# A change to a kernel

A Trainium2 kernel in raw Bass. Each change is traced through the code before it is run; then its result is given, and at the end why.

## The inputs

From the reference program:

~~~python
D_MODEL = 1024
BATCH = 1
SEQ = 256
DEPTH = 2
HEAD_DIM = 64
ROPE_THETA = 10000.0
NORM_EPS = 1e-6
NEG_INF = -1e30
D_FF = 4 * D_MODEL
Q_BLOCK = 128
MAX_POS_OFFSET = 4096
MLA_HEADS = 8
MLA_Q_RANK = 384
MLA_KV_RANK = 256
MLA_NOPE = 64
MLA_ROPE = 32
MLA_V = 64
DIL_CONFIGS = ((128, 1), (512, 4), (2048, 16))
DIL_GROUPS = len(DIL_CONFIGS)
DIL_HEADS = 4
DIFF_HEADS = 4
DIFF_DIM = 64
MOBA_HEADS = 8
MOBA_BLOCK = 256
MOBA_TOPK = 3
MOBA_Q_CHUNK = 32
N_EVEN = (DEPTH + 1) // 2
N_ODD = DEPTH // 2
EVEN_IN = MLA_Q_RANK + MLA_KV_RANK + MLA_ROPE + 3 * DIL_GROUPS * DIL_HEADS * HEAD_DIM
EVEN_OUT = MLA_HEADS * MLA_V + DIL_HEADS * HEAD_DIM
ODD_IN = 3 * DIFF_HEADS * 2 * DIFF_DIM + 3 * MOBA_HEADS * HEAD_DIM
ODD_OUT = DIFF_HEADS * 2 * DIFF_DIM + MOBA_HEADS * HEAD_DIM
GRID_W = 64
CTX_LEN = 256
N_EVEN_2 = (DEPTH + 1) // 2
N_ODD_2 = DEPTH // 2
C_HYENA = D_MODEL // 2
C_NA = D_MODEL - C_HYENA
NA_HEAD_DIM = 32
NA_HEADS = C_NA // NA_HEAD_DIM
NA_WIN_R = 8
def setup_inputs(seed=0):
    out = dict(first_inputs(seed))
    for name, value in second_inputs(seed + 1).items():
        if name != "x":
            out[name + "_2"] = value
    return out
def setup_inputs(seed=0):
    import zlib
    import numpy as np
    out = dict(_drawn_inputs(seed))
    spreads = {}
    factors = {'mla_q_lat_norm': 3.303,
     'mla_q_norm': 2.969,
     'mla_k_norm': 2.714,
     'dil_q_norm': 4.504,
     'dil_k_norm': 3.349,
     'diff_k_norm': 4.126,
     'moba_q_norm': 3.867,
     'moba_k_norm': 4.651,
     'hy_short_b_2': 2.991,
     'hy_f_freq_2': 4.273,
     'na_rpb_2': 8.479,
     'final_g_2': 8.3,
     'b_router_2': 2.951}
    for name, (base, spread) in spreads.items():
        noise = np.random.default_rng([zlib.crc32(name.encode()), seed]).standard_normal(out[name].shape)
        drawn = base * np.exp(spread * noise) if base else spread * noise
        out[name] = __import__('jax').numpy.asarray(drawn.astype(out[name].dtype))
    for name, factor in factors.items():
        out[name] = (out[name] * factor).astype(out[name].dtype)
    return out
~~~

## The kernel

This version passes the check below. Parts that the changes do not touch are left out, as marked.

~~~python
from contextlib import ExitStack
import numpy as np
import concourse.bass as bass
from concourse import mybir
F32 = mybir.dt.float32
I32 = mybir.dt.int32
ALU = mybir.AluOpType
ACT = mybir.ActivationFunctionType
X_AXIS = mybir.AxisListType.X
D = 1024
EPS = 1e-6
NEG = -1e30
SLOT = 4096
NSLOT = 4
TWO_PI = 6.283185307179586
MAGIC = 12582912.0
class Queue:
    def __init__(self, eng, sem, chain):
        self.eng, self.sem, self.chain = eng, sem, chain
        self.count = 0
        self.seen = {}
        self.last = None
    def need(self, tokens):
        for t in tokens:
            if t is None:
                continue
            if isinstance(t, list):
                self.need(t)
                continue
            sem, value = t
            if self.seen.get(id(sem), 0) < value:
                self.seen[id(sem)] = value
                self.eng.wait_ge(sem, value)
    def op(self, fn, *after, inc=True):
        if self.chain:
            self.need([self.last])
        self.need(after)
        ins = fn(self.eng)
        if inc:
            self.count += 1
            ins.then_inc(self.sem, 1)
            self.last = (self.sem, self.count)
        return self.last
    def dma(self, out, in_, sem, total, *after):
        self.need(after)
        self.eng.dma_start(out, in_).then_inc(sem, 16)
        return (sem, total)
class Buf:
    def __init__(self, ap):
        self.ap = ap
        self.free = []
# ... lines 52 to 77 left out
    def rows(time, which):
        fr = np.arange(256)[None, :]
        w = 2 * np.pi * ((time[:, None] * fr) % 512) / 512
        if which == "re":
            return np.cos(w)
        im = -np.sin(w)
        if which == "im":
            im[:, 0] = np.cos(np.pi * time)
        if which == "im0":
            im[:, 0] = 0.0
        return im
# ... lines 89 to 107 left out
def lay(inputs):
    rpb = np.asarray(inputs["na_rpb_2"])[0]
    r, c = np.arange(256) // 64, np.arange(256) % 64
    start = np.clip(c - 8, 0, 48)
    ok = (c[None, :] >= start[:, None]) & (c[None, :] < start[:, None] + 16)
    ri = r[None, :] - r[:, None] + 7
    ci = np.clip(c[None, :] - c[:, None] + 15, 0, 30)
    bias = np.where(ok[None], rpb[:, ri, ci], np.float32(NEG))
    w = np.asarray(inputs["w_router_2"])[0]
    return {"na_bias": np.ascontiguousarray(bias.transpose(1, 0, 2).reshape(256, 4096)),
            "router": np.ascontiguousarray(w.reshape(8, 128, 8).transpose(1, 0, 2).reshape(128, 64)),
            **pack_tables_2()}
def build(nc, a, dbg=None):
    ctx = ExitStack()
    with ctx:
        _build(nc, a, ctx, dbg or {})
def _build(nc, a, ctx, dbg):
    sbuf = ctx.enter_context(nc.sbuf_tensor("sbuf", [128, 52900], F32))
    psum = ctx.enter_context(nc.psum_tensor("psum", [128, 4096], F32))
    sem = lambda name: ctx.enter_context(nc.semaphore(name))
    S = Queue(nc.sync, sem("q_sp"), False)
    T = Queue(nc.tensor, sem("q_pe"), False)
    V = Queue(nc.vector, sem("q_dve"), True)
    A = Queue(nc.scalar, sem("q_act"), True)
    G = Queue(nc.gpsimd, sem("q_pool"), True)
    top = [0]
    def region(words):
        r = sbuf[:, top[0]:top[0] + words]
        top[0] += words
        return r
    def v3(ap, n):
        return ap.rearrange("p (a b) -> p a b", a=n)
    ring = [region(SLOT) for _ in range(NSLOT)]
    X = v3(region(2048), 2)
    XN = v3(region(2048), 2)
    HT = v3(region(2048), 8)
    grow_r = region(4096)
    GROW = [grow_r[:, 1024 * i:1024 * i + 1024] for i in range(4)]
    acc_r = region(2048)
    ACC = [Buf(acc_r[:, 512 * i:512 * i + 512]) for i in range(4)]
    IDENT = region(128)
    ONES = region(128)
    TRI = region(128)
    IOTA = region(128)
    MB_ = region(384)
    IB_ = region(64)
    TABS = region(1856)
    SM = region(800)
    ROWS = region(128)
    VC = region(128)
    sc = region(52900 - top[0])
    DMASK = sc[:, 0:768]
    small = [0]
    def tiny(words):
        r = SM[:, small[0]:small[0] + words]
        small[0] += words
        assert small[0] <= 800
        return r
    bank = [Buf(psum[:, 512 * i:512 * i + 512]) for i in range(8)]
    s_const, s_vec = sem("s_const"), sem("s_vec")
    n_const, n_vec = [0], [0]
    def const(dst, src):
        n_const[0] += 16
        A.dma(dst, src, s_const, n_const[0])
    SS = tiny(64)
    RS = tiny(64)
    INVF = tiny(32)
    LAM = tiny(8)
    MODC = [[tiny(8) for _ in range(4)] for _ in range(4)]
    CTXC = [tiny(8) for _ in range(2)]
    row_n = [0]
    row_zero = G.op(lambda e: e.memset(ROWS, 0.0))
    def rows_of(src, at=None):
        n, w = src.shape
        r = row_n[0] if at is None else at
        row_n[0] = r + n
        n_vec[0] += 16
        A.dma(ROWS[r:r + n, 0:w], src, s_vec, n_vec[0], row_zero)
        return VC[:, r:r + n]
# ... lines 187 to 189 left out
    CC = rows_of(fold(a["c_ctx_2"]))
    NW = [rows_of(fold(a[n][l])) for l in range(2) for n in ("norm_mix", "norm_mlp")]
    NW += [rows_of(fold(a["norm_g_2"][l, k])) for l in range(2) for k in range(2)]
    QLN = rows_of(fold(a["mla_q_lat_norm"][0]))
    KVLN = rows_of(fold(a["mla_kv_lat_norm"][0]))
    SUBLN = rows_of(fold(a["diff_subln"][0]))
    rows_of(a["positions"][0].rearrange("(k p) -> k p", p=128).bitcast(F32), 96)
    POS = VC[:, 96:98]
    FB1 = rows_of(a["hy_f_b1_2"])
    FB2 = rows_of(a["hy_f_b2_2"])
    FFREQ = rows_of(a["hy_f_freq_2"][0])
# ... lines 201 to 205 left out
    bank[0].free = [vecs]
# ... lines 207 to 222 left out
    MASKB = MB_.bitcast(BF16)
    IDB = IB_.bitcast(BF16)
    V.op(lambda e: e.tensor_copy(MASKB, DMASK), consts)
    maskb = V.op(lambda e: e.tensor_copy(IDB, IDENT))
    CAUSB = MASKB[:, 128:256]
# ... lines 228 to 230 left out
    class Tile:
        def __init__(self, i, nk, nn, ready):
            self.i, self.nk, self.nn, self.ready = i, nk, nn, ready
            self.ap = ring[i][:, 0:nk * nn].rearrange("p (k n) -> p k n", k=nk)
        def done(self, *tokens):
            ring_free[self.i] = list(tokens)
    def load(w, k0, nk, n0, nn):
        i = ring_n[0] % NSLOT
        use = ring_n[0] // NSLOT + 1
        ring_n[0] += 1
        t = Tile(i, nk, nn, (s_ring[i], 16 * use))
        src = w[k0 * 128:(k0 + nk) * 128, n0:n0 + nn].rearrange("(k p) n -> p k n", p=128)
        assert ring_free[i] is not None
        S.dma(t.ap, src, s_ring[i], 16 * use, ring_free[i])
        ring_free[i] = None
        return t
    silu1 = A.op(lambda e: e.activation(C1, C1, ACT.Silu), vecs)
    A.op(lambda e: e.activation(C2, C2, ACT.Silu), vecs)
    siluc = A.op(lambda e: e.activation(CC, CC, ACT.Silu), vecs)
    s_bias = [sem(f"s_bias{i}") for i in range(4)]
    acc_n = [0]
    grow_free = [[] for _ in range(4)]
    mod_ready = {}
    def seeded(bias):
        i = acc_n[0] % 4
        use = acc_n[0] // 4 + 1
        acc_n[0] += 1
        b = ACC[i]
        z = G.op(lambda e, b=b: e.memset(b.ap, 0.0), b.free)
        r = G.dma(b.ap[0:1, :], bias, s_bias[i], 16 * use, z)
        return b, r
    def accumulate(b, ready, t, col):
        for k in range(8):
            last = V.op(lambda e, k=k: e.scalar_tensor_tensor(
                out=b.ap, in0=t.ap[:, k, :], scalar=col[:, k:k + 1], in1=b.ap,
                op0=ALU.mult, op1=ALU.add), t.ready, ready, siluc)
        return last
    def to_columns(b, done, ps, dst, j, plus):
        for c in range(4):
            tok = T.op(lambda e: e.matmul(ps.ap[:, 128 * c:128 * c + 128], b.ap[:, 128 * c:128 * c + 128],
                                          ONES, start=True, stop=True), done, c_ones, ps.free, inc=(c == 3))
        b.free = [tok]
# ... lines 273 to 280 left out
        ps.free = [r]
        return r
    ADA = [("ada_w", "ada_b", 0), ("ada_w", "ada_b", 1), ("w_ada_2", "b_ada_2", 0), ("w_ada_2", "b_ada_2", 1)]
# ... lines 284 to 287 left out
        bias = a[bn][l:l + 1, 512 * j:512 * j + 512]
        b, ready = seeded(bias)
        done = accumulate(b, ready, t, C1 if layer < 2 else C2)
# ... lines 291 to 298 left out
        which, half = j // 2, j % 2
        b, done = accs[0]
# ... lines 301 to 316 left out
    def ada(n, upto=48):
        for _ in range(n):
            if ada_next[0] < upto:
                ada_start(*pending[ada_next[0]])
                ada_next[0] += 1
                if len(open_) > 1:
                    ada_end(*open_.pop(0), bank[7])
    def mod(layer, which):
        while len(mod_ready.get((layer, which), [])) < 2:
            if not open_:
                ada(1)
            ada_end(*open_.pop(0), bank[7])
        return mod_ready[(layer, which)]
    def rstd_of(ss, rs, n, *after):
        t = V.op(lambda e: e.tensor_scalar(ss, ss, 1.0 / n, EPS, ALU.mult, ALU.add), *after)
        t = A.op(lambda e: e.activation(ss, ss, ACT.Sqrt), t)
        return V.op(lambda e: e.reciprocal(rs, ss), t)
    def norm_rows(x, xn, d, *after):
        for b in range(2):
            t = A.op(lambda e, b=b: e.activation(xn[:, b, :], x[:, b, :], ACT.Square,
                                                 accum_out=SS[:, b:b + 1]), *after)
        t = rstd_of(SS[:, 0:2], RS[:, 0:2], d, t)
        for b in range(2):
            t = V.op(lambda e, b=b: e.tensor_scalar(xn[:, b, :], x[:, b, :], RS[:, b:b + 1], None,
                                                    ALU.mult), t)
        return t
    def turn(src, dst, nch, banks, mul, add, *after, rows=128):
        toks = []
        for c in range(0, nch, 2):
# ... lines 346 to 370 left out
    def modulated(layer, k, x_ready, ht_free, meanwhile=None):
        mod(layer, (1, 4)[k])
        t = norm_rows(X, XN, D, x_ready)
        if meanwhile:
            meanwhile()
        which = (0, 1) if k == 0 else (3, 4)
        return turn(lambda b, c: XN[:, b, 128 * c:128 * c + 128], HT, 8, [bank[0], bank[1]],
                    MODC[layer][2 * k + 1], MODC[layer][2 * k],
                    t, mod(layer, which[0]), mod(layer, which[1]), ht_free)
    evac_n = [0]
    def evacuate(out, ps, tok, *after):
        evac_n[0] += 1
        if evac_n[0] % 2:
            r = V.op(lambda e: e.tensor_copy(out, ps), tok, *after)
        else:
            r = A.op(lambda e: e.copy(out, ps), tok, *after)
        return r
    rot = [0]
    def rbank(lo=4, n=3):
        rot[0] += 1
        return bank[lo + rot[0] % n]
    def project(lhs, kc, w, n, put, after, between=None, lo=2, nb=5):
        per = SLOT // 512
        for n0 in range(0, n, 512):
# ... lines 395 to 409 left out
            if between:
                between(n0 // 512)
    def add_gated(row, mod_tok, b, n0, nn, ps, tok, tmp):
        r = V.op(lambda e: e.tensor_tensor(tmp[:, 0:nn], ps, row[:, n0:n0 + nn], ALU.mult), tok, mod_tok)
        r2 = V.op(lambda e: e.tensor_tensor(X[:, b, n0:n0 + nn], X[:, b, n0:n0 + nn], tmp[:, 0:nn],
                                            ALU.add), r)
        return r, r2
    def out_project(lhs, kc, w, layer, which, tmp, after, between=None):
        row_i = (2 * layer + (which == 5)) % 4
        row = GROW[row_i]
        for k0 in range(0, kc, 4):
# ... lines 421 to 438 left out
    TR = v3(TABS[:, 576:576 + 128], 2)
    COS = v3(TABS[:, 704:768], 2)
    SIN = v3(TABS[:, 768:832], 2)
    HALFPI = tiny(1)
    def sine(out, ang, tmp_n, tmp_r, quarter, *after):
        V.op(lambda e: e.tensor_scalar(tmp_n, ang, 1.0 / TWO_PI, 0.25 * quarter, ALU.mult, ALU.add), *after)
        V.op(lambda e: e.tensor_scalar(tmp_n, tmp_n, MAGIC, MAGIC, ALU.add, ALU.subtract))
# ... lines 446 to 459 left out
        V.op(lambda e, b=b: e.tensor_scalar(TR[:, b, 0:32], INVF, POS[:, b:b + 1], None, ALU.mult), consts)
# ... lines 461 to 465 left out
    rope = {}
    def rope_table(name, d, half, scale=None):
        w = wb[name]
        if scale:
# ... lines 470 to 472 left out
        tb = v3(TABS[:, tab_off[0]:tab_off[0] + 4 * half], 2)
# ... lines 474 to 488 left out
    def bc(ap, n, shape):
        return ap.unsqueeze(n).to_broadcast(shape)
    SQ_ = tiny(96)
    RQ_ = tiny(96)
    def stats(src, tmp, ss, *after):
        n, e_ = src.shape[1], src.shape[2]
        tv = tmp.ap[:, 0:n * e_].rearrange("p (n e) -> p n e", n=n)
        t = A.op(lambda e: e.activation(tv, src, ACT.Square), tmp.free, *after)
        t = V.op(lambda e: e.tensor_reduce(ss, tv, X_AXIS, ALU.add), t)
        tmp.free = [t]
        return t
    def rotate(E, src, rs, name, b, dr, t1, t2, *after):
        ta, tb, ready = rope[name]
        n, d = src.shape[1], src.shape[2]
# ... lines 503 to 512 left out
    ND = tiny(8)
    SUMS = tiny(8)
    def attention(jobs, P, PT, s_banks, t_banks, depth, between=None):
        n = len(jobs)
        st = [dict() for _ in jobs]
        def span(banks):
            f = bank.index(banks[0])
            return psum[:, 512 * f:512 * (f + len(banks))], [x for q in banks for x in q.free]
# ... lines 521 to 547 left out
        def two(i):
# ... lines 549 to 563 left out
            st[i]["r"] = r
        def three(i):
            j = jobs[i]
            if "pv" in j:
                toks = [st[q]["r"] for q in range(i + 1) if "r" in st[q]][-2:]
                t, r = j["pv"](toks)
                j["pt"][0].free = [t]
                if r:
                    ends.append(r)
# ... lines 573 to 582 left out
        return ends
    def head_rows(o_banks, h, per, dv, v, dst, both):
        r0 = dv * (h % per)
        ob = o_banks[(h // per) % len(o_banks)]
        def pv(pt, nkb):
            def f(toks):
                for kb in range(nkb):
                    q0 = 0 if (both or kb % 2 == 0) else 128
                    last = T.op(lambda e: e.matmul(ob.ap[r0:r0 + dv, q0:256], v(kb), pt[:, kb, q0:256],
                                                   start=(kb == 0), stop=(kb == nkb - 1)),
                                toks, ob.free, inc=(kb == nkb - 1))
                if h % per != per - 1:
                    return last, None
                r = evacuate(dst, ob.ap[:, 0:256], last)
                ob.free = [r]
                return last, r
            return f
        return pv
    def causal_jobs(qt, kt, pt, pv, after):
        out = []
        for b in range(2):
            w = 128 * (b + 1)
            out.append(dict(scores=[(qt(b), kt(w), 0, w, True, False), (IDB, CAUSB, 128 * b, 128, False, True)],
                            cols=w, blocks=[128 * k for k in range(b + 1)],
                            pt=(pt, v3(pt.ap, 2)[:, 0:b + 1, 128 * b:128 * b + 128]), after=after))
        out[1]["pv"] = pv(v3(pt.ap, 2), 2)
        return out
    hv = lambda ap, n: ap.rearrange("p (n e) -> p n e", n=n)
    dump_n = [0]
    dumps = []
    def dump(name, src, tok):
        if name in dbg:
            s_ = sem(f"s_d{len(dumps)}")
            dumps.append(S.dma(dbg[name], src, s_, 16, tok))
    ONEB = [[bank[i]] for i in range(8)]
    O = XN
    OT = HT
# ... lines 620 to 623 left out
    U = v3(sc[:, 0:6144], 2)
    KV = v3(sc[:, 6144:8192], 2)
    Q = v3(sc[:, 8192:9728], 2)
    QT = v3(sc[:, 9728:11776], 8)
    KT = v3(sc[:, 11776:13824], 8)
    QT2 = v3(sc[:, 13824:15360], 6)
    KT2 = v3(sc[:, 15360:16896], 6)
    TMP = [sc[:, 16896 + 384 * i:17280 + 384 * i] for i in range(4)]
    SQT = [Buf(sc[:, 18432 + 768 * i:19200 + 768 * i]) for i in range(2)]
    KF = U[:, :, 672:1440]
    LT = HT
# ... lines 635 to 637 left out
    lat = {}
    def put_u(b, n0, nn, ps, tok):
        r = evacuate(U[:, b, n0:n0 + nn], ps, tok)
        t_u.setdefault(n0, []).append(r)
        return r
# ... lines 643 to 664 left out
    DQ, DK, DV = 672, 672 + 768, 672 + 1536
    SD, RD = SQ_[:, 0:48], RQ_[:, 0:48]
# ... lines 667 to 678 left out
    qd, kvd = [], []
    def put_q(b, n0, nn, ps, tok):
        r = A.op(lambda e: e.copy(Q[:, b, n0:n0 + nn], ps), tok)
        qd.append(r)
        return r
    def put_kv(b, n0, nn, ps, tok):
        r = A.op(lambda e: e.copy(KV[:, b, n0:n0 + nn], ps), tok)
        kvd.append(r)
        return r
# ... lines 688 to 697 left out
    SM_, RM_ = SQ_[:, 48:80], RQ_[:, 48:80]
    SQM = [Buf(U[:, i, 0:384]) for i in range(2)]
    for x in SQM:
        x.free = [lat_turned]
    prep, mp = [], {}
    def k_parts(b, E):
        def f():
            cp = (lambda o, i, *w: A.op(lambda e: e.copy(o, i), *w)) if E is A else \
                 (lambda o, i, *w: G.op(lambda e: e.tensor_copy(o, i), *w))
            cp(hv(KF[:, b, :], 8)[:, :, 0:64], hv(KV[:, b, :], 8)[:, :, 0:64], kvd, dturned)
            mp[("kf", b)] = cp(hv(KF[:, b, :], 8)[:, :, 64:96], bc(U[:, b, 640:672], 1, [128, 8, 32]), u_done)
        return f
    def mla_stats(b, isk, h0):
        def f():
            src = (KF if isk else Q)[:, b, 96 * h0:96 * h0 + 384]
            i = 16 * b + 8 * isk + h0
            mp["s"] = stats(hv(src, 4), SQM[h0 // 4], SM_[:, i:i + 4], mp[("kf", b)], qd)
        return f
    def mla_rstd():
        mp["rs"] = rstd_of(SM_, RM_, 96, mp["s"])
    def mla_rotate(b, isk, h0):
        def f():
            src = (KF if isk else Q)[:, b, 96 * h0:96 * h0 + 384]
            i = 16 * b + 8 * isk + h0
            mp[(isk, b)] = rotate(V if b == 0 else G, hv(src, 4), RM_[:, i:i + 4], "mla_k_norm" if isk else "mla_q_norm",
                                  b, 32, TMP[2 * b], TMP[2 * b + 1], mp["rs"])
        return f
# ... lines 725 to 728 left out
    def some(i):
        for _ in range(3):
            if prep:
                prep.pop(0)()
    xnf = XN.rearrange("p a b -> p (a b)")
    P = [Buf(U[:, i, 1440:2208]) for i in range(2)]
    PT = [Buf(xnf[:, 0:1536]), Buf(sc[:, 18432:19968])]
    for x in P:
        x.free = [dturned]
    PT[0].free = [in_done]
    PT[1].free = SQT[0].free + SQT[1].free
    OB = [bank[6], bank[7]]
# ... lines 741 to 770 left out
    P = [Buf(sc[:, 16896 + 256 * i:17152 + 256 * i]) for i in range(4)]
    PT = [Buf(xnf[:, 512 * i:512 * i + 512]) for i in range(2)]
    for x in P:
        x.free = [mp[(1, 0)], mp[(1, 1)]]
    for x in PT:
        x.free = [dil_end]
# ... lines 777 to 783 left out
    xt = out_project(out_lhs, 6, a["even_w_out"][0], 0, 2, sc[:, 8192:8704], ot, between=lambda j: ada(1))
    dump("d_x0", X, xt)
    HID = v3(sc[:, 0:8192], 32)
    def mlp(l, layer, xt, tmp, upto, aside=None):
        ht = modulated(layer, 1, xt, (T.sem, T.count))
        hid = []
        tb = [Buf(tmp[:, 512 * i:512 * i + 512]) for i in range(2)]
# ... lines 791 to 815 left out
    xt = mlp(0, 0, xt, sc[:, 8192:9216], 34)
# ... lines 817 to 824 left out
    AT = [v3(sc[:, 6144 + 1024 * i:7168 + 1024 * i], 4) for i in range(4)]
    TMP = [sc[:, 10240 + 512 * i:10752 + 512 * i] for i in range(4)]
    P = [Buf(sc[:, 12288 + 256 * i:12544 + 256 * i]) for i in range(4)]
    PT = [Buf(sc[:, 13312 + 512 * i:13824 + 512 * i]) for i in range(2)]
    SQT = [Buf(sc[:, 14336 + 512 * i:14848 + 512 * i]) for i in range(2)]
    LV = sc[:, 15360:15616]
    bases = ((0, "diff_q_norm"), (512, "diff_k_norm"), (1536, "moba_q_norm"), (2048, "moba_k_norm"))
    for x in SQT:
        x.free = [(T.sem, T.count)]
    t_u = {}
    heads_ready = {}
    tt = [[] for _ in range(4)]
    def put_u1(b, n0, nn, ps, tok):
        r = evacuate(U[:, b, n0:n0 + nn], ps, tok)
        t_u.setdefault(n0, []).append(r)
        return r
    def heads(i):
        base, name = bases[i]
        ss, rs = SQ_[:, 16 * i:16 * i + 16], RQ_[:, 16 * i:16 * i + 16]
        for b in range(2):
            t = stats(hv(U[:, b, base:base + 512], 8), SQT[b], ss[:, 8 * b:8 * b + 8], t_u[base])
        t = rstd_of(ss, rs, 64, t)
        for b, E in ((0, V), (1, G)):
            heads_ready[(i, b)] = rotate(E, hv(U[:, b, base:base + 512], 8), rs[:, 8 * b:8 * b + 8], name, b, 64,
                                         TMP[2 * b], TMP[2 * b + 1], t)
    def turn_heads(i, banks):
        base = bases[i][0]
        tt[i] += turn(lambda b, c: U[:, b, base + 128 * c:base + 128 * c + 128], AT[i], 4, banks, None, None,
                      heads_ready[(i, 0)], heads_ready[(i, 1)])
# ... lines 854 to 878 left out
    SUBF = tiny(4)
# ... lines 880 to 882 left out
    def mix0(p, pa, sm, tok):
        first["p"], first["pa"] = p, pa
        first["t"] = G.op(lambda e: e.tensor_scalar(pa, pa, sm, None, ALU.mult), tok)
        return first["t"]
    def mix1(p, pa, sm, tok):
        V.op(lambda e: e.tensor_tensor(sm, sm, LAM[:, 2:3], ALU.mult), tok)
        t = V.op(lambda e: e.scalar_tensor_tensor(out=pa, in0=pa, scalar=sm, in1=first["pa"], op0=ALU.mult,
                                                  op1=ALU.add), first["t"])
        first["p"].free = [t]
        return t
    o_done = []
    def diff_pv(h, pt):
        def f(toks):
            ob = OB[h % 2]
            for b in range(2):
                for kb in range(b + 1):
                    last = T.op(lambda e: e.matmul(ob.ap[:, 128 * b:128 * b + 128], pt[:, kb, 128 * b:128 * b + 128],
                                                   U[:, kb, 1024 + 128 * h:1152 + 128 * h],
                                                   start=(kb == 0), stop=(kb == b)), toks, ob.free, t_u[1024],
                                inc=(b == 1 and kb == 1))
            r = evacuate(O[:, :, 128 * h:128 * h + 128], v3(ob.ap[:, 0:256], 2), last)
            ob.free = [r]
            o_done.append(r)
            return last, None
# ... lines 907 to 946 left out
    xt = out_project(out_lhs, 8, a["odd_w_out"][0], 1, 2, TMP[0], t1_ + t2_, between=lambda j: ada(1, 40))
    dump("d_x2", X, xt)
    VC2 = tiny(64)
    KH = v3(sc[:, 15236:20356], 5)
    ROWS2 = sc[:, 14464:14592]
    FW = sc[0:64, 9216:9600]
    H1 = sc[0:64, 9600:9856]
    TN = sc[0:64, 9856:10112]
    TA = sc[0:64, 10112:10368]
    W3 = sc[0:64, 10368:12416]
    WIN = v3(sc[:, 12416:13440], 2)
    NI = v3(sc[:, 13440:14464], 2)
    SW = [VC2[:, 12 * i:12 * i + 12] for i in range(3)]
    SB = VC2[:, 36:48]
    s_v2, s_f, s_f2, s_f3 = sem("s_v2"), sem("s_f"), sem("s_f2"), sem("s_f3")
    fil = {}
    def sine_layer(ps, b, i, tok):
        t = V.op(lambda e: e.tensor_scalar(TA, ps.ap[0:64, 0:256], b[0:64, 0:1], FFREQ[0:64, i:i + 1],
                                           ALU.add, ALU.mult), tok, vecs)
        ps.free = [t]
        return sine(H1, TA, TN, H1, 0, t)
# ... lines 968 to 991 left out
    xt = mlp(1, 1, xt, sc[:, 8192:9216], 46, aside=filters)
    dump("d_x3", X, xt)
    HR = sc[:, 0:4096].rearrange("p (b o s c) -> p b o s c", b=2, o=2, s=2)
    AB = sc[:, 4096:6144]
    CX = v3(sc[:, 6168:8216], 2)
    HTC = v3(sc[:, 11288:13336], 8)
# ... lines 998 to 1012 left out
        used = (V.sem, V.count)
# ... lines 1014 to 1051 left out
    UQ = v3(sc[:, 0:3072], 2)
    ZT = v3(sc[:, 3072:6168], 12)
    ZC = v3(sc[:, 6168:9240], 12)
    KVC = v3(sc[:, 9240:11288], 2)
# ... lines 1056 to 1100 left out
    HZ = sc[:, 3072:6144].rearrange("p (b n) -> p b n", b=2)
    hz = []
    for b in range(2):
        for c4 in range(3):
# ... lines 1105 to 1112 left out
    QA = v3(sc[:, 11288:12312], 4)
    KA_ = v3(sc[:, 12312:13336], 4)
    KC = v3(sc[:, 13336:14360], 4)
    P = [Buf(sc[:, 6168 + 512 * i:6680 + 512 * i]) for i in range(4)]
    TM = v3(sc[:, 8216:9240], 2)
    PT = [Buf(XN[:, i, :]) for i in range(2)]
    pe_now = (T.sem, T.count)
    for x in P + PT:
        x.free = [pe_now]
# ... lines 1122 to 1126 left out
    YF = lambda m: UQ[:, m // 2, 512 * (m % 2):512 * (m % 2) + 512]
    SKIP = [KVC[:, o, 0:512] for o in range(2)]
    for o in range(2):
        sk = A.dma(SKIP[o], a["hy_skip_2"][0, o].partition_broadcast(128), s_f, 64 + 16 * o, [(T.sem, T.count)])
    turned = (T.sem, T.count)
# ... lines 1132 to 1164 left out
            conv["ready"] = V.op(lambda e: e.tensor_tensor(dst, TM[:, b, :], HZ[:, b, 512 * (o + 1):512 * (o + 2)],
                                                           ALU.mult), conv["tf"])
# ... lines 1167 to 1173 left out
    def convolve(i):
        seq[0] += 1
        if seq[0] % 4 == 0 and steps:
            steps.pop(0)()
    bts, jobs = [], []
    for half in range(2):
# ... lines 1180 to 1204 left out
    xt = out_project(out_lhs, 8, a["w_mix_out_2"][0], 2, 2, sc[:, 6168:6680], tot + na_done)
    dump("d_x4", X, xt)
    ada(4)
    def gated_hidden(lhs_ready, rhs, w1, w3, ncols, width, dst, tb, banks1, banks3, free, per_tile=None):
        out = []
        i = 0
        per = 512 // width
        for n0 in range(0, ncols, 512):
            nn = min(512, ncols - n0)
            t1, t3 = load(w1, 0, 8, n0, nn), load(w3, 0, 8, n0, nn)
            for c0 in range(0, nn // 128, per):
                p1, p3 = bank[banks1[i % len(banks1)]], bank[banks3[i % len(banks3)]]
                for t, ps in ((t1, p1), (t3, p3)):
                    for c in range(per):
                        for k in range(8):
                            last = T.op(lambda e: e.matmul(
                                ps.ap[:, width * c:width * c + width],
                                t.ap[:, k, 128 * (c0 + c):128 * (c0 + c) + 128], rhs[:, k, :],
                                start=(k == 0), stop=(k == 7)), t.ready, ps.free, lhs_ready,
                                inc=(c == per - 1 and k == 7))
                    if t is t1:
                        q = tb[i % 2]
                        s_ = A.op(lambda e: e.activation(q.ap, ps.ap, ACT.Silu), last, q.free)
                        ps.free = [s_]
                j = n0 // 128 + c0
                r = V.op(lambda e: e.tensor_tensor(dst[:, j:j + per, :], v3(q.ap, per), v3(p3.ap, per), ALU.mult),
                         s_, last, free)
                q.free = [r]
                p3.free = [r]
                out.append(r)
                i += 1
            t1.done(last)
            t3.done(last)
            if per_tile:
                per_tile(n0 // 512)
        return out
    ht = modulated(2, 1, xt, (T.sem, T.count))
    HF = v3(sc[:, 0:5632], 22)
    tb = [Buf(sc[:, 5632 + 512 * i:6144 + 512 * i]) for i in range(2)]
    hid = gated_hidden(ht, HT, a["ffn_w1_2"][0], a["ffn_w3_2"][0], 2816, 256, HF, tb, (4, 6), (5, 3), [],
                       per_tile=lambda j: ada(1))
    xt = out_project(lambda k, b: HF[:, k, 128 * b:128 * b + 128], 22, a["ffn_w2_2"][0], 2, 5,
                     sc[:, 5632:6144], hid, between=lambda j: ada(1))
# ... lines 1248 to 1251 left out
    ZF = sc[:, 0:4096].rearrange("p (b g n) -> p b g n", b=2, g=4)
# ... lines 1253 to 1262 left out
    YT = v3(sc[:, 4096:6144], 8)
    yt = []
    for m2 in range(4):
        ps = rbank(2, 5)
        for i in range(2):
            m = 2 * m2 + i
            g, d0 = m // 2, 128 * (m % 2)
            for b in range(2):
                T.op(lambda e: e.matmul(ps.ap[:, 256 * i:256 * i + 256], ZF[:, b, g, d0:d0 + 128], cs.ap[:, b, 0:256],
                                        start=(b == 0), stop=False), zf, ps.free, inc=False)
                t = T.op(lambda e: e.matmul(ps.ap[:, 256 * i:256 * i + 256], ZF[:, b, g, 256 + d0:384 + d0],
                                            cs.ap[:, b, 512:768], start=False, stop=(b == 1)), inc=(b == 1))
        r = evacuate(YT[:, 2 * m2:2 * m2 + 2, :], v3(ps.ap, 2), t)
        ps.free = [r]
        yt.append(r)
    cs.done(t)
    xt = out_project(lambda k, b: YT[:, k, 128 * b:128 * b + 128], 8, a["w_fourier_2"][0], 3, 2,
                     sc[:, 6144:6656], yt)
    dump("d_x6", X, xt)
    ht = modulated(3, 1, xt, (T.sem, T.count))
    g2 = mod(3, 5)
    RW = v3(sc[:, 6656:6720], 8)
    BR = sc[:, 6720:6728]
    HS = [v3(sc[:, 1024 * i:1024 * i + 1024], 8) for i in range(2)]
    HM = v3(sc[:, 2048:5632], 28)
    tb = [Buf(sc[:, 5632 + 512 * i:6144 + 512 * i]) for i in range(2)]
    YS = sc[:, 6656:7680]
    AM = v3(sc[:, 7680:9728], 2)
    PM = [v3(sc[:, 9728 + 256 * i:9984 + 256 * i], 2) for i in range(2)]
    PG = v3(sc[:, 10240:10496], 2)
    GE = [Buf(sc[:, 10496 + 256 * i:10752 + 256 * i]) for i in range(2)]
    FG = sc[:, 11008:12032]
    rs_ = [v3(sc[:, 12032 + 16 * i:12048 + 16 * i], 2) for i in range(8)]
    LG, EQ, SCO, OH1, OH2, MASK, GATE, POSN = rs_
    MXS = sc[:, 12160:12176]
    DESC = sc[:, 12176:12184]
    CNT = sc[:, 12184:12192]
    FLAG = sc[0:1, 12192:12193].bitcast(I32)
    ZP = v3(sc[:, 12194:12210], 2)
    s_r = sem("s_router")
    rl = A.dma(sc[:, 6656:6720], a["router"], s_r, 16, xt)
    rl = A.dma(BR, a["b_router_2"][0].partition_broadcast(128), s_r, 32)
    rl = A.dma(FG, a["final_g_2"].partition_broadcast(128), s_r, 48)
    ps = bank[2]
    for b in range(2):
        for k in range(8):
            t = T.op(lambda e: e.matmul(ps.ap[:, 8 * b:8 * b + 8], HT[:, k, 128 * b:128 * b + 128], RW[:, k, :],
                                        start=(k == 0), stop=(k == 7)), ht, rl, ps.free, inc=(k == 7))
    t = V.op(lambda e: e.tensor_tensor(LG, v3(ps.ap[:, 0:16], 2), bc(BR, 1, [128, 2, 8]), ALU.add), t, rl)
    ps.free = [t]
    V.op(lambda e: e.tensor_scalar(DESC, IOTA[:, 0:8], -1.0, 8.0, ALU.mult, ALU.add), consts)
    wide = [128, 2, 8]
    for i, oh in enumerate((OH1, OH2)):
        mx, m2 = MXS[:, 2 * i:2 * i + 2], MXS[:, 4:6]
        V.op(lambda e: e.tensor_reduce(mx, LG, X_AXIS, ALU.max))
# ... lines 1318 to 1331 left out
    ps = bank[3]
# ... lines 1333 to 1335 left out
    mm(ps.ap[:, 8:16], TRI, MASK[:, 1, :], True, False, False)
    mm(ps.ap[:, 8:16], ONES, MASK[:, 0, :], False, True, False)
    mm(ps.ap[:, 16:24], ONES, MASK[:, 0, :], True, False, False)
    tp = mm(ps.ap[:, 16:24], ONES, MASK[:, 1, :], False, True, True)
    V.op(lambda e: e.tensor_copy(POSN, v3(ps.ap[:, 0:16], 2)), tp)
    V.op(lambda e: e.tensor_copy(CNT, ps.ap[:, 16:24]))
    ps.free = [V.last]
    V.op(lambda e: e.tensor_reduce(MXS[:, 12:13], CNT, X_AXIS, ALU.max))
    V.op(lambda e: e.tensor_scalar(MXS[:, 13:14], MXS[:, 12:13], 128.0, None, ALU.is_gt))
    flag = V.op(lambda e: e.tensor_copy(FLAG, MXS[0:1, 13:14]))
    hs_free = [[flag], [flag]]
    pm_free = [[], []]
    ys_free, hm_free = [[]], [[]]
    am_set = [False]
    def pick(e_):
        i = e_ % 2
        for b in range(2):
            V.op(lambda e: e.tensor_scalar(PM[i][:, b, :], IOTA, POSN[:, b, e_:e_ + 1], MASK[:, b, e_:e_ + 1],
                                           ALU.is_equal, ALU.mult), pm_free[i])
            pm = V.op(lambda e: e.tensor_scalar(PG[:, b, :], PM[i][:, b, :], GATE[:, b, e_:e_ + 1], None, ALU.mult),
                      (T.sem, T.count))
        out = []
        for c4 in range(2):
            ps = bank[2 + c4]
            for c in range(4):
                for b in range(2):
                    t = T.op(lambda e: e.matmul(ps.ap[:, 128 * c:128 * c + 128],
                                                XN[:, b, 128 * (4 * c4 + c):128 * (4 * c4 + c) + 128], PM[i][:, b, :],
                                                start=(b == 0), stop=(b == 1)), pm, ps.free, inc=(c == 3 and b == 1))
            for c in range(4):
                k = 4 * c4 + c
                o, p_ = HS[i][:, k, :], ps.ap[:, 128 * c:128 * c + 128]
                s_, a_ = MODC[3][3][:, k:k + 1], MODC[3][2][:, k:k + 1]
                if c4:
                    r = V.op(lambda e: e.tensor_scalar(o, p_, s_, a_, ALU.mult, ALU.add), t, hs_free[i])
                else:
                    r = A.op(lambda e: e.activation(o, p_, ACT.Identity, bias=a_, scale=s_), t, hs_free[i],
                             mod(3, 4), mod(3, 3))
            ps.free = [r]
            out.append(r)
        pm_free[i] = [t]
        ps = bank[2]
        g = GE[i]
        for b in range(2):
            t = T.op(lambda e: e.transpose(ps.ap[:, 128 * b:128 * b + 128], PG[:, b, :], IDENT), pm, ps.free,
                     inc=(b == 1))
        r = V.op(lambda e: e.tensor_copy(g.ap, ps.ap[:, 0:256]), t, g.free)
        ps.free = [r]
        return out, r
    def scatter(e_, ge_ready, ys):
        g = GE[e_ % 2]
        for b in range(2):
            for h in range(2):
                ps = bank[2 + h]
                t = T.op(lambda e: e.matmul(ps.ap, g.ap[:, 128 * b:128 * b + 128], YS[:, 512 * h:512 * h + 512],
                                            start=True, stop=True), ge_ready, ys, ps.free)
                dst = AM[:, b, 512 * h:512 * h + 512]
                if not am_set[0]:
                    r = V.op(lambda e: e.tensor_copy(dst, ps.ap), t)
                else:
                    r = V.op(lambda e: e.tensor_tensor(dst, dst, ps.ap, ALU.add), t)
                ps.free = [r]
        am_set[0] = True
        ys_free[0] = [t]
        g.free = [t]
    def experts():
        late = None
        nxt = pick(0)
        for e_ in range(8):
            hs, ge = nxt
            def hook(j, late=late):
                if j == 0 and late:
                    scatter(*late)
            hid = gated_hidden(hs, HS[e_ % 2], a["moe_w1_2"][0, e_], a["moe_w3_2"][0, e_], 3584, 128, HM, tb,
                               (4, 6), (5, 7), hm_free[0], per_tile=hook)
            hs_free[e_ % 2] = [(T.sem, T.count)]
            if e_ < 7:
                nxt = pick(e_ + 1)
            for k0 in range(0, 28, 4):
                t = load(a["moe_w2_2"][0, e_], k0, 4, 0, 1024)
                for h in range(2):
                    for k in range(4):
                        last = T.op(lambda e: e.matmul(bank[h].ap, HM[:, k0 + k, :], t.ap[:, k, 512 * h:512 * h + 512],
                                                       start=(k0 + k == 0), stop=(k0 + k == 27)),
                                    t.ready, bank[h].free, hid, inc=(k == 3))
                    if k0 == 24:
                        r = evacuate(YS[:, 512 * h:512 * h + 512], bank[h].ap, last, ys_free[0])
                        bank[h].free = [r]
                        late_y = (late_y + [r]) if h else [r]
                t.done(last)
            hm_free[0] = [last]
            late = (e_, ge, late_y)
        scatter(*late)
    experts()
    regs = nc.alloc_registers("over", [q.eng.engine for q in (S, T, V, A)])
    for q in (V, A, T, S):
        q.need([flag, (V.sem, V.count)])
        q.eng.reg_load(regs[q.eng.engine], FLAG)
    with nc.If_cmp(regs, 0, "IS_NE"):
        V.op(lambda e: e.tensor_scalar(POSN, POSN, -128.0, None, ALU.add))
        experts()
        V.need([V.last])
    V = Queue(nc.vector, sem("q_dve_end"), True)
    A = Queue(nc.scalar, sem("q_act_end"), True)
    row = GROW[3]
    for b in range(2):
        V.op(lambda e: e.tensor_tensor(AM[:, b, :], AM[:, b, :], row, ALU.mult), g2)
        t = V.op(lambda e: e.tensor_tensor(X[:, b, :], X[:, b, :], AM[:, b, :], ALU.add))
    for b in range(2):
        t = A.op(lambda e: e.activation(XN[:, b, :], X[:, b, :], ACT.Square, accum_out=SS[:, b:b + 1]), t)
# ... lines 1446 to 1455 left out
_SKIP = ("na_rpb_2", "w_router_2", "positions")
def kernel(**inputs):
# ... lines 1458 to 1466 left out
    for name, v in arrays.items():
        a[name] = nc.dram_tensor(f"in_{name}", v.shape, _mybir.dt.from_np(v.dtype), kind="ExternalInput").ap()
    a["out"] = nc.dram_tensor("out_0", (1, 256, 1024), _mybir.dt.float32, kind="ExternalOutput").ap()
# ... lines 1470 to 1473 left out
~~~

## The check

Each version is built for the chip and then run in the instruction-level simulator with its race detector on. The run must end, and the outputs must be finite and agree with the reference within bounds. A version can fail by a data race, a semaphore race, a deadlock, NaN or inf, wrong values, a read of memory that it has not written, or a refusal by the build. The simulator fills memory that was never written with NaN and refuses most reads of bytes that still belong to an earlier tile.

## Change 1, to the kernel above

~~~diff
--- before.py
+++ after.py
@@ -122,7 +122,13 @@
     with ctx:
         _build(nc, a, ctx, dbg or {})
 def _build(nc, a, ctx, dbg):
-    sbuf = ctx.enter_context(nc.sbuf_tensor("sbuf", [128, 52900], F32))
+    twin = {}
+    def memory(name, words):
+        with nc.sbuf_tensor(name + "_r", [128, words], mybir.dt.float32r) as r:
+            twin[name] = r
+        return ctx.enter_context(nc.sbuf_tensor(name, [128, words], F32))
+    def rounded(view):
+        return bass.AP(tensor=twin[view.tensor.name], offset=view.offset, ap=view.ap)
     psum = ctx.enter_context(nc.psum_tensor("psum", [128, 4096], F32))
     sem = lambda name: ctx.enter_context(nc.semaphore(name))
     S = Queue(nc.sync, sem("q_sp"), False)
@@ -131,13 +137,15 @@
     A = Queue(nc.scalar, sem("q_act"), True)
     G = Queue(nc.gpsimd, sem("q_pool"), True)
     top = [0]
+    SC = 20356
     def region(words):
         r = sbuf[:, top[0]:top[0] + words]
         top[0] += words
         return r
     def v3(ap, n):
         return ap.rearrange("p (a b) -> p a b", a=n)
-    ring = [region(SLOT) for _ in range(NSLOT)]
+    ring = [memory(f"ring{i}", SLOT)[:, :] for i in range(NSLOT)]
+    sbuf = memory("sbuf", 52900 - NSLOT * SLOT - SC)
     X = v3(region(2048), 2)
     XN = v3(region(2048), 2)
     HT = v3(region(2048), 8)
@@ -155,7 +163,7 @@
     SM = region(800)
     ROWS = region(128)
     VC = region(128)
-    sc = region(52900 - top[0])
+    sc = memory("sc", SC)[:, :]
     DMASK = sc[:, 0:768]
     small = [0]
     def tiny(words):
@@ -244,6 +252,43 @@
         S.dma(t.ap, src, s_ring[i], 16 * use, ring_free[i])
         ring_free[i] = None
         return t
+    class Stream:
+        def __init__(self, descs, hi, piece):
+            self.descs, self.hi, self.words = list(descs), hi, piece
+            self.n = 0
+            self.ready = []
+            self.cut = []
+            self.tile = None
+            self.ahead(len(hi))
+        def ahead(self, count):
+            for _ in range(count):
+                if not self.cut:
+                    if not self.descs:
+                        return
+                    t = load(*self.descs.pop(0))
+                    per = self.words // t.nn
+                    self.cut = [(t, k, min(per, t.nk - k)) for k in range(0, t.nk, per)]
+                t, k, nk = self.cut.pop(0)
+                h = self.hi[self.n % len(self.hi)]
+                self.n += 1
+                src = t.ap[:, k:k + nk, :]
+                hi = v3(h.ap[:, 0:nk * t.nn], nk)
+                r = A.op(lambda e: e.copy(rounded(hi), src), t.ready, h.free)
+                h.free = None
+                r = V.op(lambda e: e.tensor_tensor(rounded(src), src, hi, ALU.subtract), r)
+                self.ready.append((t, k, nk, rounded(hi), rounded(src), r, h))
+        def piece(self):
+            return self.ready.pop(0)
+        def used(self, p, token):
+            t, k, nk, _, _, _, h = p
+            h.free = [token]
+            if k + nk == t.nk:
+                t.done(token)
+            self.ahead(1)
+    def three(out, l, r, start, stop, *after, inc=False):
+        T.op(lambda e: e.matmul(out, l[0], r[0], start=start, stop=False), *after, inc=False)
+        T.op(lambda e: e.matmul(out, l[0], r[1], start=False, stop=False), inc=False)
+        return T.op(lambda e: e.matmul(out, l[1], r[0], start=False, stop=stop), inc=inc)
     silu1 = A.op(lambda e: e.activation(C1, C1, ACT.Silu), vecs)
     A.op(lambda e: e.activation(C2, C2, ACT.Silu), vecs)
     siluc = A.op(lambda e: e.activation(CC, CC, ACT.Silu), vecs)
@@ -1281,26 +1326,26 @@
     dump("d_x6", X, xt)
     ht = modulated(3, 1, xt, (T.sem, T.count))
     g2 = mod(3, 5)
-    RW = v3(sc[:, 6656:6720], 8)
-    BR = sc[:, 6720:6728]
-    HS = [v3(sc[:, 1024 * i:1024 * i + 1024], 8) for i in range(2)]
-    HM = v3(sc[:, 2048:5632], 28)
-    tb = [Buf(sc[:, 5632 + 512 * i:6144 + 512 * i]) for i in range(2)]
-    YS = sc[:, 6656:7680]
-    AM = v3(sc[:, 7680:9728], 2)
-    PM = [v3(sc[:, 9728 + 256 * i:9984 + 256 * i], 2) for i in range(2)]
-    PG = v3(sc[:, 10240:10496], 2)
-    GE = [Buf(sc[:, 10496 + 256 * i:10752 + 256 * i]) for i in range(2)]
-    FG = sc[:, 11008:12032]
-    rs_ = [v3(sc[:, 12032 + 16 * i:12048 + 16 * i], 2) for i in range(8)]
+    RW = v3(sc[:, 0:64], 8)
+    BR = sc[:, 64:72]
+    HS = [[v3(sc[:, 1024 * (2 * i + j):1024 * (2 * i + j) + 1024], 8) for j in range(2)] for i in range(2)]
+    HM = [v3(sc[:, 4096 + 3584 * i:7680 + 3584 * i], 28) for i in range(2)]
+    tb = [Buf(sc[:, 11264 + 512 * i:11776 + 512 * i]) for i in range(2)]
+    hb = [Buf(sc[:, 12288 + 512 * i:12800 + 512 * i]) for i in range(2)]
+    AM = v3(sc[:, 13312:15360], 2)
+    GE = [Buf(sc[:, 15600 + 256 * i:15856 + 256 * i]) for i in range(2)]
+    FG, YS = GROW[0], GROW[1]
+    PM = [v3(GROW[2][:, 256 * i:256 * i + 256], 2) for i in range(2)]
+    PG = v3(GROW[2][:, 512:768], 2)
+    HI = [Buf(x) for x in (sc[:, 16112:18160], sc[:, 18160:20208], HT.rearrange("p a b -> p (a b)"), acc_r)]
+    rs_ = [v3(sc[:, 15360 + 16 * i:15376 + 16 * i], 2) for i in range(8)]
     LG, EQ, SCO, OH1, OH2, MASK, GATE, POSN = rs_
-    MXS = sc[:, 12160:12176]
-    DESC = sc[:, 12176:12184]
-    CNT = sc[:, 12184:12192]
-    FLAG = sc[0:1, 12192:12193].bitcast(I32)
-    ZP = v3(sc[:, 12194:12210], 2)
+    MXS = sc[:, 15488:15504]
+    DESC = sc[:, 15504:15512]
+    CNT = sc[:, 15512:15520]
+    FLAG = sc[0:1, 15520:15521].bitcast(I32)
     s_r = sem("s_router")
-    rl = A.dma(sc[:, 6656:6720], a["router"], s_r, 16, xt)
+    rl = A.dma(sc[:, 0:64], a["router"], s_r, 16, xt)
     rl = A.dma(BR, a["b_router_2"][0].partition_broadcast(128), s_r, 32)
     rl = A.dma(FG, a["final_g_2"].partition_broadcast(128), s_r, 48)
     ps = bank[2]
@@ -1346,15 +1391,19 @@
     hs_free = [[flag], [flag]]
     pm_free = [[], []]
     ys_free, hm_free = [[]], [[]]
+    pg_free = [[]]
     am_set = [False]
+    for h in HI:
+        h.free = [(T.sem, T.count), (V.sem, V.count), (A.sem, A.count)]
     def pick(e_):
         i = e_ % 2
         for b in range(2):
             V.op(lambda e: e.tensor_scalar(PM[i][:, b, :], IOTA, POSN[:, b, e_:e_ + 1], MASK[:, b, e_:e_ + 1],
                                            ALU.is_equal, ALU.mult), pm_free[i])
             pm = V.op(lambda e: e.tensor_scalar(PG[:, b, :], PM[i][:, b, :], GATE[:, b, e_:e_ + 1], None, ALU.mult),
-                      (T.sem, T.count))
+                      pg_free[0])
         out = []
+        HF_ = v3(GROW[1], 8)
         for c4 in range(2):
             ps = bank[2 + c4]
             for c in range(4):
@@ -1364,21 +1413,26 @@
                                                 start=(b == 0), stop=(b == 1)), pm, ps.free, inc=(c == 3 and b == 1))
             for c in range(4):
                 k = 4 * c4 + c
-                o, p_ = HS[i][:, k, :], ps.ap[:, 128 * c:128 * c + 128]
+                o, p_ = HF_[:, k, :], ps.ap[:, 128 * c:128 * c + 128]
                 s_, a_ = MODC[3][3][:, k:k + 1], MODC[3][2][:, k:k + 1]
                 if c4:
-                    r = V.op(lambda e: e.tensor_scalar(o, p_, s_, a_, ALU.mult, ALU.add), t, hs_free[i])
+                    r = V.op(lambda e: e.tensor_scalar(o, p_, s_, a_, ALU.mult, ALU.add), t, ys_free[0])
                 else:
-                    r = A.op(lambda e: e.activation(o, p_, ACT.Identity, bias=a_, scale=s_), t, hs_free[i],
+                    r = A.op(lambda e: e.activation(o, p_, ACT.Identity, bias=a_, scale=s_), t, ys_free[0],
                              mod(3, 4), mod(3, 3))
             ps.free = [r]
-            out.append(r)
+            hi, lo = (HS[i][j][:, 4 * c4:4 * c4 + 4, :] for j in range(2))
+            f = HF_[:, 4 * c4:4 * c4 + 4, :]
+            r = A.op(lambda e: e.copy(rounded(hi), f), r, hs_free[i])
+            out.append(V.op(lambda e: e.tensor_tensor(rounded(lo), f, hi, ALU.subtract), r))
+        ys_free[0] = [V.last]
         pm_free[i] = [t]
         ps = bank[2]
         g = GE[i]
         for b in range(2):
             t = T.op(lambda e: e.transpose(ps.ap[:, 128 * b:128 * b + 128], PG[:, b, :], IDENT), pm, ps.free,
                      inc=(b == 1))
+        pg_free[0] = [t]
         r = V.op(lambda e: e.tensor_copy(g.ap, ps.ap[:, 0:256]), t, g.free)
         ps.free = [r]
         return out, r
@@ -1399,30 +1453,73 @@
         ys_free[0] = [t]
         g.free = [t]
     def experts():
+        descs = []
+        for e_ in range(8):
+            for j in range(7):
+                descs += [(a[w][0, e_], 0, 8, 512 * j, 512) for w in ("moe_w1_2", "moe_w3_2")]
+            descs += [(a["moe_w2_2"][0, e_], k0, 4, 0, 1024) for k0 in range(0, 28, 4)]
+        stream = Stream(descs, HI, 2048)
         late = None
         nxt = pick(0)
+        n = 0
         for e_ in range(8):
             hs, ge = nxt
-            def hook(j, late=late):
-                if j == 0 and late:
-                    scatter(*late)
-            hid = gated_hidden(hs, HS[e_ % 2], a["moe_w1_2"][0, e_], a["moe_w3_2"][0, e_], 3584, 128, HM, tb,
-                               (4, 6), (5, 7), hm_free[0], per_tile=hook)
-            hs_free[e_ % 2] = [(T.sem, T.count)]
+            i = e_ % 2
+            xs = lambda k: (rounded(HS[i][0][:, k, :]), rounded(HS[i][1][:, k, :]))
+            turned, waiting = [], None
+            def finish(j, q, r):
+                ps = bank[2 + j % 2]
+                for c in range(4):
+                    t = T.op(lambda e: e.transpose(ps.ap[:, 128 * c:128 * c + 128], q.ap[:, 128 * c:128 * c + 128], IDENT),
+                             r, ps.free, inc=(c == 3))
+                q.free = [t]
+                hi, lo = (HM[m][:, 4 * j:4 * j + 4, :] for m in range(2))
+                t = A.op(lambda e: e.copy(rounded(hi), v3(ps.ap, 4)), t, hm_free[0])
+                t = V.op(lambda e: e.tensor_tensor(rounded(lo), v3(ps.ap, 4), hi, ALU.subtract), t)
+                ps.free = [t]
+                turned.append(t)
+            for j in range(7):
+                pair = (bank[4 + 2 * (n % 2)], bank[5 + 2 * (n % 2)])
+                q, hq = tb[n % 2], hb[n % 2]
+                n += 1
+                for m, ps in enumerate(pair):
+                    for half in range(2):
+                        p = stream.piece()
+                        for k in range(p[2]):
+                            last = three(ps.ap, xs(p[1] + k), (p[3][:, k, :], p[4][:, k, :]), p[1] + k == 0,
+                                         p[1] + k == 7, p[5], ps.free, hs, inc=(k == p[2] - 1))
+                        stream.used(p, last)
+                    if m == 0:
+                        s_ = A.op(lambda e: e.activation(q.ap, ps.ap, ACT.Silu), last, q.free)
+                        ps.free = [s_]
+                        if waiting:
+                            finish(*waiting)
+                            waiting = None
+                        if j == 0 and late:
+                            scatter(*late)
+                r = V.op(lambda e: e.tensor_tensor(hq.ap, q.ap, ps.ap, ALU.mult), s_, last, hq.free)
+                q.free = [r]
+                ps.free = [r]
+                waiting = (j, hq, r)
+            hs_free[i] = [last]
             if e_ < 7:
                 nxt = pick(e_ + 1)
+            finish(*waiting)
             for k0 in range(0, 28, 4):
-                t = load(a["moe_w2_2"][0, e_], k0, 4, 0, 1024)
-                for h in range(2):
-                    for k in range(4):
-                        last = T.op(lambda e: e.matmul(bank[h].ap, HM[:, k0 + k, :], t.ap[:, k, 512 * h:512 * h + 512],
-                                                       start=(k0 + k == 0), stop=(k0 + k == 27)),
-                                    t.ready, bank[h].free, hid, inc=(k == 3))
-                    if k0 == 24:
-                        r = evacuate(YS[:, 512 * h:512 * h + 512], bank[h].ap, last, ys_free[0])
-                        bank[h].free = [r]
-                        late_y = (late_y + [r]) if h else [r]
-                t.done(last)
+                for half in range(2):
+                    p = stream.piece()
+                    for k in range(p[2]):
+                        kk = k0 + p[1] + k
+                        for h in range(2):
+                            last = three(bank[h].ap, (rounded(HM[0][:, kk, :]), rounded(HM[1][:, kk, :])),
+                                         (p[3][:, k, 512 * h:512 * h + 512], p[4][:, k, 512 * h:512 * h + 512]),
+                                         kk == 0, kk == 27, p[5], bank[h].free, turned, inc=(k == p[2] - 1 and h == 1))
+                    stream.used(p, last)
+            late_y = []
+            for h in range(2):
+                r = evacuate(YS[:, 512 * h:512 * h + 512], bank[h].ap, last, ys_free[0])
+                bank[h].free = [r]
+                late_y.append(r)
             hm_free[0] = [last]
             late = (e_, ge, late_y)
         scatter(*late)
@@ -1433,6 +1530,8 @@
         q.eng.reg_load(regs[q.eng.engine], FLAG)
     with nc.If_cmp(regs, 0, "IS_NE"):
         V.op(lambda e: e.tensor_scalar(POSN, POSN, -128.0, None, ALU.add))
+        for h in HI:
+            h.free = [(T.sem, T.count)]
         experts()
         V.need([V.last])
     V = Queue(nc.vector, sem("q_dve_end"), True)
~~~

### Trace

1. Hunks in order.
- `memory`/`rounded`: each SBUF tensor gets a float32r twin, allocated and released just before the F32 tensor.
- `SC = 20356`; `ring0..3`, `sbuf` (16160 words) and `sc` become separate tensors.
- `Stream`: loads weight tiles, splits pieces into hi (`HI`, ScalarE) and lo (in place in the ring, VectorE); `three` issues three float32r matmuls.
- MoE layout: new offsets in `sc`; `FG`, `YS`, `PM`, `PG` move to `GROW[0..2]`; `HI` covers two `sc` ranges, `HT`, `acc_r`.
- `pg_free`, initial `h.free`.
- `pick`: writes `HF_` (`GROW[1]`, same bytes as `YS`), splits into `HS[i][0/1]`.
- `experts`: banks 4-7 for w1/w3, `finish` on banks 2/3, w2 on banks 0/1.
- `If` body resets `HI` frees.

2. Space. 4×4096 + 16160 + 20356 = 52900 words = 211,600 bytes, the old total. The regions of `sbuf` add up: 3×2048 + 4096 + 2048 + 4×128 + 384 + 64 + 1856 + 800 + 128 + 128 = 16160. `KH` ends at 20356, equal to `SC`. Each twin is freed before its F32 tensor is allocated, so the peak is unchanged.

3. Twin addresses. `twin[view.tensor.name]` is keyed by the F32 name, with the same shape and 4-byte elements, so offset and steps carry over. The twin aliases only if the allocator hands out the freed address again, which the printed lines do not show. `rounded(hi)` is written through the twin and `hi` is read through the F32 name, so this aliasing is load-bearing. The Trainium skill does not say how a released tensor is treated, nor whether ScalarE and VectorE may write float32r.

4. Layout of `sc`. HS 0-4096, HM 4096-11264, tb 11264-12288, hb 12288-13312, AM 13312-15360, `rs_` 15360-15488, MXS/DESC/CNT/FLAG to 15521, GE 15600-16112, HI 16112-20208. These are disjoint. RW/BR (0-72) lie in `HS[0][0]`, whose first write waits `hs_free = [flag]`; `flag` follows the router's readers on the chained V queue. The RW load over `ZF` bytes waits `xt`, which follows the matmuls that read `ZF`.

5. `FG = GROW[0]`: is it written under a reader? The row index is `(2*layer + (which==5)) % 4`: (2,2)→0, (2,5)→1, (3,2)→2, (3,5)→3. The last user of row 0 is layer 2's mix projection. The `FG` DMA is issued on the ACT queue after the wait on `xt` of (3,2), so it is later. `PM`/`PG` in row 2 are written by V after its own `add_gated` reads. All `ada` work is forced to end by `mod(3, 5)`; the writers in `ada_end` are left out. `s_r` is only waited at 48, the full count.

6. Initial `HI` frees. `HT` is last read by the router matmuls and `acc_r` by the last matmul of `ada_end`; the tokens are the current T, V, A counts, taken after both. Closed by `h.free = [(T.sem, T.count), ...]`.

7. `Stream` by hand. w1 tile: nn=512, per=4, pieces k=0,4. w2 tile: nk=4, nn=1024, per=2, pieces k=0,2. Each is 2048 words. Every tile has two pieces, so piece p is in tile p//2, slot (p//2)%4, buffer `HI[p%4]`. `ahead(4)` loads tiles 0,1. `used(0)` sets `HI[0].free`, then piece 4 takes `HI[0]` and loads tile 2. `used(1)` marks tile 0 done. Tile 4 loads at `used(4)`, slot 0 already released; the assert holds. Pieces: 8×(14+7)×2 = 336, consumed 28+14 per expert. The slot's `done` token is the last matmul of its second piece, which waited on V's in-place write `p[5]`; the Trainium skill (TensorE: Matmul & The Clock Gate) states matmuls complete in program order, so one token covers the earlier ones. The subtract waits on the A copy, which waited `t.ready`. Every wait names an already emitted instruction, so no cycle forms.

8. `pick(0)`. A writes `HF_[:,0:4]`, V writes `HF_[:,4:8]`; the A copy waits `r`, and the subtract waits the copy. `ys_free = [V.last]` is the c4=1 subtract. `PG` waits `pg_free`, the previous transposes. Bank 2 is reused after `ps.free = [r]`, the last evacuation. Closed.

9. `YS` against `HF_`, e_=0. Sequence: `pick(1)` writes and consumes `HF_`, sets `ys_free`; the `YS` evacuations wait on it. e_=1, j=0: `scatter(0)` reads `YS`, sets `ys_free = [t]`; `pick(2)` waits on that t. At e_=7 there is no pick; the evacuation waits the t of `scatter(6)`. `pick(1)` waits `pick(0)`'s subtract. In the second `experts()`, `pick(0)` waits `scatter(7)`. `GE[0]` is rewritten in `pick(2)` after `g.free = [t]`. Each pair is ordered.

10. w1/w3 groups. The output is [128 tokens, 512], one bank; `start` only on the first matmul of k=0. n=0: banks 4,5, tb0, hb0; n=1: banks 6,7; Silu waits `q.free`, the product waits `hq.free`. `finish(0)` is emitted during j=1, before the product of j=2 reads `hb0.free`. `finish(6)` with n=6 (hb0) precedes the next expert's n=7 (hb1), and n=8 sees its token. Bank 2 in `finish`: A reads, then V waits A, so the two never share the bank at once. `HM` writes wait `hm_free`, the previous w2's last matmul; `HM[m][:, 4j+c, :]` holds hidden-on-partition, as lhsT needs. w2 waits all of `turned`; banks 0 and 1 hold separate groups, start at kk=0, stop at kk=27, and `last` (h=1) covers bank 0 by program order. `HS[i]` rewrite waits `hs_free[i]`, the last w3 matmul.

11. Stale first frees. `tb`, `hb`, `GE`, `AM` start with empty frees over bytes last used before `xt`; their writers follow waits on later T tokens. `ahead(4)`'s A copies are behind the HI tokens.

12. `If` body. `HI.free` is T's count; the last T op is `scatter(7)`'s matmul, after every HI reader, and V's reads of hi precede those matmuls. G is not used in `experts`. The `POSN` update precedes `pick` on chained V.

13. Values. hi+lo with three products drops only lo·lo. The xs closure uses the current `i`, called within the same trip.

14. Weighing. No unordered pair, cycle or index fault was found in the printed lines. The riskiest new access is the shared `GROW[1]` for `HF_` and `YS`, closed by `ys_free[0] = [V.last]` and the t of `scatter`. The residual risk is unseen: twin aliasing through a released tensor and float32r rules at build. The forecast is a pass.

Verdict before the run: it passes the check (chance of passing: 66 in 100).

### Result

The version read memory that it had not written, or went out of bounds.

~~~text
RuntimeError: Attempt to read data for sbuf tensor sc (id: 17) accessed memory that's potentially conflicting with
  - sc_r (line 127, 
~~~

## Trying a fix

The message, which is cut after `sc_r (line 127,`, refuses a read made through `sc` of bytes that belong to `sc_r`, its float32r twin. Since the two names conflict in memory, they do share addresses. `experts` builds the `Stream` first: `ahead(4)` takes `HI[0]`, which is `sc[:, 16112:18160]`, writes it through `rounded(hi)`, and the next subtract reads `hi` through `sc`. The change's twin names set this off; every wait between the two is in place. A repair has to read split data by the name that wrote it. `pick` repeats the slip on `HS` and `finish` on `HM`, so all three subtracts need it. Their first inputs, `src`, `f` and PSUM, were written by plain names and stay. The matmuls already read the twins, so patching the subtracts suffices and keeps the declared rounding.

~~~diff
--- before.py
+++ after.py
@@ -276,5 +276,5 @@
                 r = A.op(lambda e: e.copy(rounded(hi), src), t.ready, h.free)
                 h.free = None
-                r = V.op(lambda e: e.tensor_tensor(rounded(src), src, hi, ALU.subtract), r)
+                r = V.op(lambda e: e.tensor_tensor(rounded(src), src, rounded(hi), ALU.subtract), r)
                 self.ready.append((t, k, nk, rounded(hi), rounded(src), r, h))
         def piece(self):
@@ -1425,5 +1425,5 @@
             f = HF_[:, 4 * c4:4 * c4 + 4, :]
             r = A.op(lambda e: e.copy(rounded(hi), f), r, hs_free[i])
-            out.append(V.op(lambda e: e.tensor_tensor(rounded(lo), f, hi, ALU.subtract), r))
+            out.append(V.op(lambda e: e.tensor_tensor(rounded(lo), f, rounded(hi), ALU.subtract), r))
         ys_free[0] = [V.last]
         pm_free[i] = [t]
@@ -1476,5 +1476,5 @@
                 hi, lo = (HM[m][:, 4 * j:4 * j + 4, :] for m in range(2))
                 t = A.op(lambda e: e.copy(rounded(hi), v3(ps.ap, 4)), t, hm_free[0])
-                t = V.op(lambda e: e.tensor_tensor(rounded(lo), v3(ps.ap, 4), hi, ALU.subtract), t)
+                t = V.op(lambda e: e.tensor_tensor(rounded(lo), v3(ps.ap, 4), rounded(hi), ALU.subtract), t)
                 ps.free = [t]
                 turned.append(t)
~~~

Every piece of `HI`, `HS` and `HM` is now written and read through its twin, and a ring slot is rewritten through its plain name by the load before `src` is read. No wait, count or address changes. The risks are a VectorE subtract that mixes a float32 and a float32r input, and a value or race fault in the later expert code, which the first run never reached. The direct match with the message makes a pass likelier than not. Chance of passing: 77 in 100.

The patched version passed the check.

The pass confirms that reading `hi` through the twin satisfies the check and that the build takes a subtract with mixed float32 and float32r inputs; the patched version was not run on a chip. No run tested the `pick` or `finish` hunk alone. Addresses, waits and order are unchanged and only the name and dtype of one input differ, so the patch mainly quiets the ownership check. It gives up no overlap and no part of the change.

## Why change 1 failed

The rule comes from the check's statement: most reads of bytes that still belong to an earlier tile are refused under another name, whatever the waits. Before the change `sbuf` was the only SBUF tensor over these bytes in the printed lines, and its slices kept writer and reader under that name.

By the code, each subtract already waits on its copy's token and uses the same `view.offset` and `view.ap`, so likely only the checker objects.

The trace in hindsight. Step 3 stood on the fault: "`rounded(hi)` is written through the twin and `hi` is read through the F32 name, so this aliasing is load-bearing." It asked whether the addresses coincide, and took a shared address as what the read needs. It never asked under which name those bytes were last written, although the check states its ownership rule.

Steps 7, 8 and 10 closed the three subtracts on order alone, as in "the subtract waits the copy". Step 14 then filed the twin under "The residual risk is unseen", though the mismatch is printed three times.

One smaller gap is in step 7: "slot (p//2)%4" leaves out the value of `ring_n[0]` on entry, which the printed lines do not give, so its slot numbers are relative. The release order it derives does not depend on that value. The counts 16160, 52900 and 336 hold. The patched version passed with the waits as they were, which bears out the order that steps 7, 8 and 10 traced for these subtracts.

To carry over. When a change adds a second tensor name over the same SBUF bytes, such as a float32r twin, check for every read that the last write to those bytes used the same name. A correct wait and a matching address do not satisfy the simulator's ownership check.
